# A change to a kernel

A Trainium2 kernel in Tile. Each change is traced through the code before it is run; then its result is given, and at the end why.

## The inputs

From the reference program:

~~~python
D_MODEL = 1024
BATCH = 1
SEQ = 512
DEPTH = 2
BLOCK_Q = 128
EPS = 1e-6
NEG_INF = -1e30
ROPE_THETA = 10000.0
MLA_HEADS = 8
MLA_Q_RANK = 256
MLA_KV_RANK = 128
MLA_NOPE = 64
MLA_ROPE = 32
MLA_QK = MLA_NOPE + MLA_ROPE
MLA_V = 64
SB_HEADS = 8
SB_DIM = 64
SB_WIDTH = SB_HEADS * SB_DIM
FOX_HEADS = 16
FOX_DIM = 64
FOX_WIDTH = FOX_HEADS * FOX_DIM
D_FF = ((8 * D_MODEL // 3 + 255) // 256) * 256
EVEN_IN = MLA_Q_RANK + MLA_KV_RANK + MLA_ROPE + 3 * SB_WIDTH
EVEN_OUT = MLA_HEADS * MLA_V + SB_WIDTH
ODD_IN = 3 * FOX_WIDTH + FOX_HEADS
ODD_OUT = FOX_WIDTH
DEPTH_2 = 1
N_MEM = 256
MLSTM_HEADS = 4
MLSTM_HEAD_DIM = D_MODEL // MLSTM_HEADS
MLSTM_DIM = MLSTM_HEADS * MLSTM_HEAD_DIM
MLSTM_CHUNK = 128
CONV_WIDTH = 4
SGU_GROUPS = 8
SGU_GROUP_DIM = D_MODEL // SGU_GROUPS
SGU_DIM = SGU_GROUPS * SGU_GROUP_DIM
SGU_CHUNK = 128
N_BRANCH = 2
IN_WIDTHS = (2 * MLSTM_DIM, MLSTM_DIM, MLSTM_DIM, MLSTM_HEADS, MLSTM_HEADS, SGU_DIM, SGU_DIM, N_BRANCH * D_MODEL)
def setup_inputs(seed=0):
    out = dict(first_inputs(seed))
    for name, value in second_inputs(seed + 1).items():
        if name != "x":
            out[name + "_2"] = value
    return out
def setup_inputs(seed=0):
    import zlib
    import numpy as np
    out = dict(_drawn_inputs(seed))
    spreads = {}
    factors = {'l0_mla_q_a_norm': 3.482,
     'l0_mla_q_norm': 2.677,
     'l0_mla_k_norm': 2.927,
     'norm_mix_g_2': 4.083,
     'b_gate_2': 8.0,
     'conv_b_2': 35.214,
     'mh_norm_g_2': 8.0,
     'sgu_norm_g_2': 5.923,
     'b_s_2': 5.2,
     'norm_x_g_2': 8.0,
     'norm_mem_g_2': 8.0,
     'norm_moe_g_2': 3.078,
     'b_rg_2': 29.988,
     'b_re_2': 19.912,
     'norm_f_g_2': 7.947}
    for name, (base, spread) in spreads.items():
        noise = np.random.default_rng([zlib.crc32(name.encode()), seed]).standard_normal(out[name].shape)
        drawn = base * np.exp(spread * noise) if base else spread * noise
        out[name] = __import__('jax').numpy.asarray(drawn.astype(out[name].dtype))
    for name, factor in factors.items():
        out[name] = (out[name] * factor).astype(out[name].dtype)
    return out
~~~

## The kernel

This version passes the check below. Parts that the changes do not touch are left out, as marked.

~~~python
from contextlib import ExitStack
import concourse.bass as bass
import concourse.tile as tile
from concourse import mybir
F32 = mybir.dt.float32
F32R = mybir.dt.float32r
BF = mybir.dt.bfloat16
I32 = mybir.dt.int32
U32 = mybir.dt.uint32
AF = mybir.ActivationFunctionType
ALU = mybir.AluOpType
AX = mybir.AxisListType
PSUM = bass.MemoryType.PSUM
D = 1024
S = 512
EPS = 1e-6
class K:
    def __init__(self, ctx, tc, a, o):
        self.ctx, self.tc, self.nc, self.a, self.o = ctx, tc, tc.nc, a, o
        nc = tc.nc
        e = ctx.enter_context
        self.const = e(tc.tile_pool(name="const", bufs=1))
        self.tmp = e(tc.tile_pool(name="tmp", bufs=2))
        self.wstack = e(ExitStack())
        self.act = self.wstack.enter_context(tc.tile_pool(name="act", bufs=1))
        self.wp = self.wstack.enter_context(tc.tile_pool(name="wp", bufs=1))
        self.ps = e(tc.tile_pool(name="ps", bufs=4, space=PSUM))
        self.pt = e(tc.tile_pool(name="pt", bufs=2, space=PSUM))
        self.pa = e(tc.tile_pool(name="pa", bufs=2, space=PSUM))
        c = self.const
        i = c.tile([128, 128], I32, name="jp")
        nc.gpsimd.iota(i[:], pattern=[[1, 128]], base=0, channel_multiplier=-1)
        self.jp = i
        self.ident = c.tile([128, 128], F32, name="ident")
        nc.vector.tensor_scalar(self.ident[:], i[:], 0.0, None, op0=ALU.is_equal)
        self.identb = c.tile([128, 128], BF, name="identb")
        nc.vector.tensor_scalar(self.identb[:], i[:], 0.0, None, op0=ALU.is_equal)
        self.mask_q = c.tile([128, 128], BF, name="mask_q")
        nc.vector.tensor_scalar(self.mask_q[:], i[:], 0.0, -1e30, op0=ALU.is_gt, op1=ALU.mult)
        self.x = c.tile([128, 4, D], F32, name="x")
    def mark(self, name):
        pass
    def table(self, name):
        self.tc.keep_in_program_order(self.nc.scalar.preload_act_table_set(name))
    def at(self):
        return self.pa.tile([128, 512], F32, name="at", tag="at")
    def mm(self):
        return self.ps.tile([128, 512], F32, name="mm", tag="mm")
    def tr(self):
        return self.pt.tile([128, 512], F32, name="tr", tag="tr")
    def wload(self, src, nk, C):
# ... lines 52 to 54 left out
        for k0 in range(0, nk, kb):
            n = min(kb, nk - k0)
            raw = self.wp.tile([128, 2048], F32, name="raw", tag="raw", bufs=2)
            r3 = raw[:, : n * C].rearrange("p (k c) -> p k c", c=C)
            nc.sync.dma_start(r3, src[:, k0:k0 + n, :])
            for s0 in range(0, n, max(1, kb // 2)):
                m = min(max(1, kb // 2), n - s0)
                hi = self.wp.tile([128, 1024], F32R, name="whi", tag="whi", bufs=4)
                lo = self.wp.tile([128, 1024], F32R, name="wlo", tag="wlo", bufs=4)
# ... lines 64 to 73 left out
    def mm3(self, ps, ahi, alo, bhi, blo, start, stop):
        mt = self.nc.tensor.matmul
        mt(ps, ahi, bhi, start=start, stop=False)
        mt(ps, ahi, blo, start=False, stop=False)
        mt(ps, alo, bhi, start=False, stop=stop)
    def ws(self, src, nk, C, hT, evac, N=512):
        nj = C // 128
        ps = [None] * nj
        for piece in self.wload(src, nk, C):
            for j in range(nj):
                if piece[0][0] == 0:
                    ps[j] = self.mm()
                for k, hi, lo in piece:
                    bh, bl = hT(k)
                    self.mm3(ps[j][:, :N], hi[:, j * 128:(j + 1) * 128], lo[:, j * 128:(j + 1) * 128], bh, bl, k == 0, k == nk - 1)
                if piece[-1][0] == nk - 1:
                    evac(j, ps[j])
    def ts(self, *args, **kw):
        for _ in self.ts_steps(*args, **kw):
            pass
    def ts_steps(self, src, nk, C, hT, evac, nt=4, first=False, last=False, whole=False):
        ps = [None] * nt
        n = -(-nk // 2)
        sizes = [1] * n
        if whole:
            sizes = [n]
        elif first and n > 2:
            sizes = [3] + [1] * (n - 3)
        elif last and n > 2:
            sizes = [1] * (n - 3) + [3]
        pieces = self.wload(src, nk, C)
        for size in sizes:
            group = [kk for _ in range(size) for kk in next(pieces)]
            for t in range(nt):
                if group[0][0] == 0:
                    ps[t] = self.mm()
                for k, hi, lo in group:
                    ah, al = hT(k)
                    sl = slice(t * 128, (t + 1) * 128)
                    self.mm3(ps[t][:, :C], ah[:, sl], al[:, sl], hi, lo, k == 0, k == nk - 1)
                if group[-1][0] == nk - 1:
                    evac(t, ps[t])
                yield
    def rstd(self, out, ss, n, act=False):
        nc = self.nc
        w = ss.shape[-1]
        P = ss.shape[0]
        v = self.tmp.tile([128, 8], F32, name="rs_v", tag="rs_v")[:P, :w]
        r = self.tmp.tile([128, 8], F32, name="rs_r", tag="rs_r")[:P, :w]
        q = self.tmp.tile([128, 8], F32, name="rs_q", tag="rs_q")[:P, :w]
# ... lines 124 to 138 left out
    def bcast(self, src, n, name, pool=None, tag=None):
        t = (pool or self.tmp).tile([128, n], F32, name=name, tag=tag or name, bufs=1)
        self.nc.gpsimd.dma_start(t[:], bass.AP(tensor=src.tensor, offset=src.offset, ap=[[0, 128], [1, n]]))
        return t
    def norm_tile(self, src, gb, n=D, act=True):
        nc = self.nc
        xn = self.tmp.tile([128, D], F32, name="xn", tag="xn")[:, :n]
        ss = self.tmp.tile([128, 1], F32, name="ss", tag="ss", bufs=4)
        nc.scalar.activation(xn, src, AF.Square, accum_out=ss[:])
        rs = self.tmp.tile([128, 1], F32, name="rs", tag="rs", bufs=4)
        self.rstd(rs[:], ss[:], n, act)
        nc.vector.scalar_tensor_tensor(xn, src, rs[:], gb, op0=ALU.mult, op1=ALU.mult)
        return xn
    def split_out(self, ps, hi, lo):
        self.nc.scalar.copy(hi, ps)
        self.nc.vector.tensor_tensor(out=lo, in0=ps, in1=hi.bitcast(F32), op=ALU.subtract)
    def to_T(self, src, nk, hi, lo, t):
        nc = self.nc
        for k0 in range(0, nk, 4):
            m = min(4, nk - k0)
            pt = self.tr()
            for k in range(m):
                nc.tensor.transpose(pt[:, k * 128:(k + 1) * 128], src[:, (k0 + k) * 128:(k0 + k + 1) * 128], self.ident[:])
            p3 = pt[:, : m * 128].rearrange("p (k c) -> p k c", c=128)
            self.split_out(p3, hi[:, k0:k0 + m, t * 128:(t + 1) * 128], lo[:, k0:k0 + m, t * 128:(t + 1) * 128])
    def new_T(self, nk=8, N=512):
        hi = self.act.tile([128, nk, N], F32R, name="hThi", tag="hThi")
        lo = self.act.tile([128, nk, N], F32R, name="hTlo", tag="hTlo")
        return hi, lo
    def norm_T(self, gb, act=True):
        hi, lo = self.new_T()
        with self.tc.high_priority(offset=500):
            for t in range(4):
                xn = self.norm_tile(self.x[:, t, :], gb[:], act=act)
                self.to_T(xn, 8, hi, lo, t)
        return lambda k: (hi[:, k], lo[:, k])
    def ffn(self, g, wgu, wdn):
        nc = self.nc
        gb = self.bcast(g, D, "gb")
        with self.tc.tile_pool(name="ff", bufs=1) as fp:
            def pair():
                return (fp.tile([128, 512], F32R, name="fhi", tag="fhi", bufs=13),
                        fp.tile([128, 512], F32R, name="flo", tag="flo", bufs=13))
            w0 = []
            for k0 in (0, 4):
                raw = self.wp.tile([128, 2048], F32, name="raw", tag="raw", bufs=2)
# ... lines 185 to 190 left out
            for (b0, b1) in ((0, 6), (6, 11)):
                hs = []
                for b in range(b0, b1):
                    pg = {}
                    def evac(j, ps):
                        if j < 2:
                            sg = fp.tile([128, 512], F32, name="sg", tag="sg", bufs=3)
                            nc.scalar.activation(sg[:], ps[:], AF.Silu)
                            pg[j] = sg
                            return
                        sg = pg[j - 2]
                        hi, lo = pair()
                        nc.vector.tensor_tensor(out=sg[:], in0=sg[:], in1=ps[:], op=ALU.mult)
                        nc.scalar.copy(hi[:], sg[:])
                        nc.vector.tensor_tensor(out=lo[:], in0=sg[:], in1=hi[:].bitcast(F32), op=ALU.subtract)
                        hs.append((hi, lo))
# ... lines 207 to 220 left out
                for half in range(2):
                    def evac2(t, ps):
                        xs = self.x[:, t, half * 512:(half + 1) * 512]
                        nc.vector.tensor_tensor(out=xs, in0=xs, in1=ps[:], op=ALU.add)
                    self.ts(wdn[half][:, 2 * b0:2 * b1, :], nk, 512, lambda k: (hs[k][0][:], hs[k][1][:]), evac2, last=b0 > 0 and half == 1)
    def copy(self, i, out, src):
        if i % 2:
            self.nc.vector.tensor_copy(out, src)
        else:
            self.nc.scalar.copy(out, src)
    def attn_pair(self, pool, kp, q, k, v, ohi, olo):
        nc = self.nc
        po = self.mm()
        for i in range(4):
            n = (i + 1) * 128
            for h in range(2):
                ps = self.at()
                nc.tensor.matmul(ps[:, :n], q(h)[:kp, i * 128:n], k(h)[:kp, :n], start=True, stop=False)
                nc.tensor.matmul(ps[:, i * 128:n], self.identb[:], self.mask_q[:], start=False, stop=True)
                nm = pool.tile([128, 1], F32, name="nm", tag="nm", bufs=4)
                nc.vector.tensor_reduce(out=nm[:], in_=ps[:, :n], op=ALU.max, axis=AX.X, negate=True)
                p = pool.tile([128, 512], F32, name="p", tag="p", bufs=3)
                l = pool.tile([128, 1], F32, name="l", tag="l", bufs=4)
                nc.scalar.activation(p[:, :n], ps[:, :n], AF.Exp, bias=nm[:], accum_out=l[:])
                nc.vector.reciprocal(l[:], l[:])
                nc.vector.tensor_scalar(p[:, :n], p[:, :n], l[:], None, op0=ALU.mult)
                pt = self.tr()
                for b in range(i + 1):
                    nc.tensor.transpose(pt[:, b * 128:(b + 1) * 128], p[:, b * 128:(b + 1) * 128], self.ident[:])
                pT = pool.tile([128, 512], F32, name="pT", tag="pT", bufs=3)
                self.copy(i + h, pT[:, :n], pt[:, :n])
                for b in range(i + 1):
                    nc.tensor.matmul(po[h * 64:(h + 1) * 64, i * 128:n], v(h, b), pT[:, b * 128:(b + 1) * 128], start=b == 0, stop=b == i)
        self.split_out(po[:], ohi, olo)
    def sb_head(self, pool, q, k, v, po):
        nc = self.nc
        sps = {}
        for kb in (3, 2, 1, 0):
            n = 512 - kb * 128
            z = self.mm()
            nc.tensor.matmul(z[:, :n], k[:, kb * 128:(kb + 1) * 128], q[:, kb * 128:], start=True, stop=False)
            nc.tensor.matmul(z[:, :128], self.identb[:], self.mask_s[:], start=False, stop=True)
            sp = pool.tile([128, 512], F32, name="sp", tag="sp", bufs=5)
            nc.scalar.activation(sp[:, :n], z[:, :n], AF.Abs)
# ... lines 265 to 268 left out
            for b in range(3, kb, -1):
                nc.tensor.matmul(z[:, (b - kb) * 128:n], self.nones[:], sps[b][:, :512 - b * 128], start=False, stop=False, skip_group_check=True)
            nc.tensor.matmul(z[:, :n], self.ntri[:], sp[:, :n], start=False, stop=True, skip_group_check=True)
            a = pool.tile([128, 512], F32, name="a", tag="a", bufs=4)
            nc.scalar.activation(a[:, :n], z[:, :n], AF.Exp)
# ... lines 274 to 276 left out
    def sincos(self, pool, pos, keep):
        nc = self.nc
        pi32 = pool.tile([128, 4], I32, name="pos_i")
        nc.sync.dma_start(pi32[:], pos[0].rearrange("(t p) -> p t", p=128))
        pf = pool.tile([128, 4], F32, name="pos_f")
        nc.vector.tensor_copy(pf[:], pi32[:])
        inv = pool.tile([128, 16], F32, name="inv")
        for i, f in enumerate(INV_FREQ):
            nc.gpsimd.memset(inv[:, i:i + 1], f)
        ang = pool.tile([128, 4, 16], F32, name="ang")
        for t in range(4):
            nc.vector.tensor_scalar(ang[:, t], inv[:], pf[:, t:t + 1], None, op0=ALU.mult)
        n = pool.tile([128, 4, 16], F32, name="ang_n")
# ... lines 290 to 294 left out
        cos = keep.tile([128, 4, 16], F32, name="cos")
        sin = keep.tile([128, 4, 16], F32, name="sin")
# ... lines 297 to 304 left out
    def rope(self, pool, x, t, H):
# ... lines 306 to 310 left out
        m = [pool.tile([128, H, 16], F32, name=f"rp{i}", tag=f"rp{i}", bufs=2) for i in range(4)]
# ... lines 312 to 317 left out
    def heads_T(self, src, H, w, dst, t):
        nc = self.nc
        for h0 in range(0, H, 4):
            pt = self.tr()
            m = min(4, H - h0)
            for h in range(m):
                nc.tensor.transpose(pt[:w, h * 128:(h + 1) * 128], src[:, h0 + h, :], self.ident[:])
            self.copy(t, dst[:w, h0:h0 + m, t * 128:(t + 1) * 128], pt[:w, : m * 128].rearrange("p (h c) -> p h c", c=128))
    def even(self):
        with ExitStack() as self.ectx:
            self.even_()
    def even_(self):
        nc, a, tc = self.nc, self.a, self.tc
        ex = tc.tile_pool
        hT = self.norm_T(self.bcast(a["l0_attn_norm"], D, "gb"), act=False)
# ... lines 333 to 336 left out
        self.mask_s = c.tile([128, 128], BF, name="mask_s")
        nc.vector.tensor_scalar(self.mask_s[:], self.jp[:], 0.0, -1e30, op0=ALU.is_le, op1=ALU.mult)
        self.ntri = c.tile([128, 128], F32, name="ntri")
        nc.vector.tensor_scalar(self.ntri[:], self.jp[:], 0.0, -1.0, op0=ALU.is_le, op1=ALU.mult)
        self.nones = c.tile([128, 128], F32, name="nones")
        nc.vector.memset(self.nones[:], -1.0)
        self.table("natural_log_exp_and_others")
        with ex(name="e_act", bufs=1) as ea:
            sq = ea.tile([128, 4, 512], F32, name="sb_q")
            sk = ea.tile([128, 4, 512], F32, name="sb_k")
            sv = ea.tile([128, 4, 512], F32, name="sb_v")
            mq = ea.tile([128, 8, 512], F32, name="mla_q")
            mk = ea.tile([128, 8, 512], F32, name="mla_k")
            mv = ea.tile([128, 4, 512], F32, name="mla_v")
            with ex(name="e_pre", bufs=1) as ep:
# ... lines 352 to 356 left out
                cqh = ep.tile([128, 2, 512], F32R, name="cqh")
                cql = ep.tile([128, 2, 512], F32R, name="cql")
                ckh = ep.tile([128, 1, 512], F32R, name="ckh")
                ckl = ep.tile([128, 1, 512], F32R, name="ckl")
                kr = ep.tile([128, 4, 32], F32, name="kr")
                krs = ep.tile([128, 4], F32, name="krs")
                krr = ep.tile([128, 4, 96], F32, name="krr")
                self.mark("e.A")
                def ev_a(t, ps):
                    pj = ep.tile([128, 416], F32, name="pj", tag="pj", bufs=2)
                    nc.scalar.copy(pj[:], ps[:, :416])
                    self.to_T(self.norm_tile(pj[:, :256], qag[:], 256), 2, cqh, cql, t)
                    self.to_T(self.norm_tile(pj[:, 256:384], kvg[:], 128), 1, ckh, ckl, t)
                    scr = ep.tile([128, 32], F32, name="scr", tag="scr", bufs=2)
                    nc.scalar.activation(scr[:], pj[:, 384:], AF.Square, accum_out=krs[:, t:t + 1])
                    nc.vector.tensor_tensor(out=krr[:, t, 64:], in0=pj[:, 384:], in1=kg[:, 64:], op=ALU.mult)
                    self.rope(ep, krr[:, t:t + 1, :], t, 1)
                self.ts(a["w_a"], 8, 416, hT, ev_a, first=True)
                self.mark("e.MLAprep")
                def ev_sq(j, ps):
                    if j % 2:
                        nc.vector.tensor_scalar(sq[:, j, :], ps[:], 0.125, None, op0=ALU.mult)
                    else:
                        nc.scalar.mul(sq[:, j, :], ps[:], 0.125)
                self.ws(a["w_sbk"], 8, 512, hT, lambda j, ps: self.copy(j, sk[:, j, :], ps[:]))
                for g in range(2):
                    def ev_uq(t, ps):
                        x = ep.tile([128, 4, 96], F32, name="qtm", tag="qtm", bufs=3)
                        sc = ep.tile([128, 4, 96], F32, name="qsc", tag="qsc", bufs=2)
                        ss = ep.tile([128, 4], F32, name="ss4", tag="ss4", bufs=2)
                        p3 = ps[:, :384].rearrange("p (h d) -> p h d", d=96)
                        nc.scalar.activation(sc[:], p3, AF.Square)
                        nc.scalar.copy(x[:], p3)
                        nc.vector.tensor_reduce(out=ss[:], in_=sc[:], op=ALU.add, axis=AX.X)
                        self.rstd(ss[:], ss[:], 96, True)
                        nc.gpsimd.tensor_tensor(out=x[:], in0=x[:], in1=qg[:, None, :].to_broadcast([128, 4, 96]), op=ALU.mult)
                        nc.vector.tensor_tensor(out=x[:], in0=x[:], in1=ss[:, :, None].to_broadcast([128, 4, 96]), op=ALU.mult)
                        self.rope(ep, x[:], t, 4)
                        self.heads_T(x, 4, 96, mq[:, 4 * g:4 * g + 4], t)
                    self.ts(a["w_uq"][g], 2, 384, lambda k: (cqh[:, k], cql[:, k]), ev_uq)
                    def ev_kv(t, ps):
                        x = ep.tile([128, 4, 96], F32, name="ktm", tag="qtm", bufs=3)
                        sc = ep.tile([128, 4, 96], F32, name="ksc", tag="qsc", bufs=2)
                        ss = ep.tile([128, 4], F32, name="ss4", tag="ss4", bufs=2)
                        p3 = ps[:, :256].rearrange("p (h d) -> p h d", d=64)
                        nc.scalar.activation(sc[:, :, :64], p3, AF.Square)
                        nc.scalar.copy(x[:, :, :64], p3)
                        nc.vector.tensor_copy(mv[:, t, g * 256:(g + 1) * 256], ps[:, 256:])
                        nc.vector.tensor_reduce(out=ss[:], in_=sc[:, :, :64], op=ALU.add, axis=AX.X)
                        nc.vector.tensor_scalar(ss[:], ss[:], krs[:, t:t + 1], None, op0=ALU.add)
                        self.rstd(ss[:], ss[:], 96, True)
                        nc.gpsimd.tensor_tensor(out=x[:, :, :64], in0=x[:, :, :64], in1=kg[:, None, :64].to_broadcast([128, 4, 64]), op=ALU.mult)
                        nc.vector.tensor_tensor(out=x[:, :, :64], in0=x[:, :, :64], in1=ss[:, :, None].to_broadcast([128, 4, 64]), op=ALU.mult)
                        nc.gpsimd.tensor_tensor(out=x[:, :, 64:], in0=krr[:, t:t + 1, 64:].to_broadcast([128, 4, 32]), in1=ss[:, :, None].to_broadcast([128, 4, 32]), op=ALU.mult)
                        self.heads_T(x, 4, 96, mk[:, 4 * g:4 * g + 4], t)
                    self.ts(a["w_ukv"][g], 1, 512, lambda k: (ckh[:, k], ckl[:, k]), ev_kv)
                    if g == 0:
                        self.ws(a["w_sbq"], 8, 512, hT, ev_sq)
                    else:
                        self.ts(a["w_sbv"], 8, 512, hT, lambda t, ps: self.copy(t, sv[:, t, :], ps[:]))
            ohi, olo = self.new_T()
            with ex(name="e_at", bufs=1) as ep:
                self.mark("e.attn")
                for pr in range(4):
                    self.attn_pair(ep, 96, lambda h: mq[:, 2 * pr + h, :], lambda h: mk[:, 2 * pr + h, :],
                                   lambda h, b: mv[:, b, (2 * pr + h) * 64:(2 * pr + h + 1) * 64], ohi[:, pr], olo[:, pr])
                    po = self.mm()
                    for h in range(2):
                        hh = 2 * pr + h
                        self.sb_head(ep, sq[h * 64:(h + 1) * 64, pr, :], sk[h * 64:(h + 1) * 64, pr, :], lambda b: sv[:, b, hh * 64:(hh + 1) * 64], po[h * 64:(h + 1) * 64])
                    self.split_out(po[:], ohi[:, 4 + pr], olo[:, 4 + pr])
        self.out_proj(a["l0_w_o"], [ohi[:, k] for k in range(8)], [olo[:, k] for k in range(8)])
    def odd(self):
        nc, a, tc = self.nc, self.a, self.tc
        self.table("natural_log_exp_and_others")
        hT = self.norm_T(self.bcast(a["l1_attn_norm"], D, "gb"))
        with tc.tile_pool(name="o_act", bufs=1) as oa:
            v = oa.tile([128, 4, D], F32, name="fv")
            dec = oa.tile([128, 4, 16], F32, name="dec")
            ndec = oa.tile([128, 4, 16], F32, name="ndec")
            gq = oa.tile([128, 1], F32, name="gq")
            gk = oa.tile([128, 1], F32, name="gk")
# ... lines 439 to 443 left out
            for b in range(2):
                t = oa.tile([128, 8, 66], F32, name=f"tm{b}")
# ... lines 446 to 449 left out
            for b in range(2):
                self.ts(a["w_fv"][b], 8, 512, hT, lambda t, ps: self.copy(t, v[:, t, b * 512:(b + 1) * 512], ps[:]), first=b == 0)
            with tc.tile_pool(name="o_f", bufs=1) as of:
                fb = of.tile([16, 1], F32, name="fb")
                nc.sync.dma_start(fb[:], a["l1_fox_f_bias"].rearrange("(d o) -> d o", o=1))
                z = of.tile([16, 512], F32, name="fz")
                e = of.tile([16, 512], F32, name="fe")
                one = of.tile([16, 512], F32, name="fone")
# ... lines 458 to 472 left out
            oh1 = oa.tile([128, 4, 512], F32R, name="oh1")
            ol1 = oa.tile([128, 4, 512], F32R, name="ol1")
            oh2 = oa.tile([128, 4, 512], F32R, name="oh2")
            ol2 = oa.tile([128, 4, 512], F32R, name="ol2")
            with tc.tile_pool(name="o_at", bufs=1) as ep:
                qk = {}
                def proj(b):
                    for n in "qk":
                        qk[n, b] = ep.tile([128, 4, 512], F32, name="f" + n, tag="f" + n, bufs=2)
                    def ev(t, ps):
                        x = tm[t % 2]
                        ss = ep.tile([128, 8], F32, name="ss8", tag="ss8", bufs=2)
                        p3 = ps[:].rearrange("p (h d) -> p h d", d=64)
                        nc.scalar.activation(x[:, :, :64], p3, AF.Square)
                        nc.vector.tensor_reduce(out=ss[:], in_=x[:, :, :64], op=ALU.add, axis=AX.X)
                        self.rstd(ss[:], ss[:], 64, True)
                        nc.vector.tensor_tensor(out=x[:, :, :64], in0=p3, in1=ss[:, :, None].to_broadcast([128, 8, 64]), op=ALU.mult)
                        hs = slice(b * 4, b * 4 + 4)
                        nc.gpsimd.tensor_copy(x[:, 0:4, 64:65], dec[:, t, hs][:, :, None])
                        nc.gpsimd.tensor_copy(x[:, 4:8, 65:66], ndec[:, t, hs][:, :, None])
                        for i, (n, gg) in enumerate((("q", gq), ("k", gk))):
                            pt = self.tr()
                            for h in range(4):
                                nc.tensor.transpose(pt[:66, h * 128:(h + 1) * 128], x[:, 4 * i + h, :], self.ident[:])
                            dst = qk[n, b][:66, :, t * 128:(t + 1) * 128]
                            src = pt[:66, :].rearrange("p (h c) -> p h c", c=128)
                            if (t + i) % 2:
                                nc.vector.tensor_scalar(dst, src, gg[:66], None, op0=ALU.mult)
                            else:
                                nc.scalar.mul(dst, src, gg[:66])
                    return self.ts_steps(a["w_fqk"][b], 8, 512, hT, ev, whole=True)
                def attn(b, oh, ol, fill=None):
                    for p in range(2):
                        if fill:
                            next(fill)
                            next(fill)
                        self.attn_pair(ep, 66, lambda h: qk["q", b][:, 2 * p + h, :], lambda h: qk["k", b][:, 2 * p + h, :],
                                       lambda h, kb: v[:, kb, (4 * b + 2 * p + h) * 64:(4 * b + 2 * p + h + 1) * 64],
                                       oh[:, 2 * (b % 2) + p], ol[:, 2 * (b % 2) + p])
                self.mark("o.proj0")
                for _ in proj(0):
                    pass
                self.mark("o.attn0")
                attn(0, oh1, ol1, proj(1))
                self.mark("o.attn1")
                attn(1, oh1, ol1, proj(2))
                self.mark("o.attn2")
                attn(2, oh2, ol2, proj(3))
                attn(3, oh2, ol2)
            self.out_proj(a["l1_w_o"], [oh1[:, k] for k in range(4)] + [oh2[:, k] for k in range(4)], [ol1[:, k] for k in range(4)] + [ol2[:, k] for k in range(4)])
    def mixer(self):
        nc, a, tc = self.nc, self.a, self.tc
# ... lines 525 to 528 left out
        hT = self.norm_T(self.bcast(a["m_norm_mix"], D, "gb"))
        with tc.tile_pool(name="m_act", bufs=1) as ma:
            qT = ma.tile([128, 4, 8, 128], F32, name="qT")
            kT = ma.tile([128, 4, 8, 128], F32, name="kT")
            v = ma.tile([128, 4, 4, 257], F32, name="va")
            vb = ma.tile([128, 4, D], F32, name="vb")
            C = ma.tile([128, 4, 2, 257], F32, name="C")
            cols = ma.tile([128, 4, 16], F32, name="cols")
            dcol = ma.tile([128, 16], F32, name="dcol")
            cw = ma.tile([128, 16, 4], F32, name="cw")
            cb = ma.tile([128, 16], F32, name="cb")
            nsel = ma.tile([4, 4, 128], F32, name="nsel")
            G = ma.tile([4, 512], F32, name="G")
            mask_t = ma.tile([128, 128], BF, name="mask_t")
# ... lines 543 to 548 left out
            for blk in range(2):
                self.ts(a["m_w_v"][blk], 8, 512, hT, lambda t, ps: self.copy(t, v[:, t, 2 * blk:2 * blk + 2, :256], ps[:].rearrange("p (h d) -> p h d", d=256)), first=blk == 0)
            with tc.tile_pool(name="m_if", bufs=1) as mi:
                bi = mi.tile([4, 1], F32, name="bi")
                bf = mi.tile([4, 1], F32, name="bf")
                nc.sync.dma_start(bi[:], a["m_b_if"][0, 0:4].rearrange("(d o) -> d o", o=1))
                nc.sync.dma_start(bf[:], a["m_b_if"][0, 4:8].rearrange("(d o) -> d o", o=1))
                ig = mi.tile([4, 512], F32, name="ig")
                z = mi.tile([4, 512], F32, name="zf")
                b = mi.tile([4, 512], F32, name="bcum")
                rs = mi.tile([4, 512], F32, name="reset")
                zero = mi.tile([4, 512], F32, name="zero")
                R = mi.tile([128, 512], F32, name="R")
                m = mi.tile([4, 8], F32, name="m")
                dg = mi.tile([4, 4, 4], F32, name="dg")
                sel = mi.tile([4, 4], F32, name="sel")
                ones = mi.tile([4, 128], F32, name="ones4")
# ... lines 566 to 573 left out
                def ev_if(j, ps):
# ... lines 575 to 588 left out
                    for c in range(4):
                        sl = slice(c * 128, (c + 1) * 128)
                        e = slice(c * 128 + 127, c * 128 + 128)
                        nG = mi.tile([4, 1], F32, name="nG", tag="nG", bufs=2)
# ... lines 593 to 598 left out
                    dd = mi.tile([4, 4, 4], F32, name="dd")
                    tt(out=dd[:], in0=dg[:, 0:1, :].to_broadcast([4, 4, 4]), in1=sel[:, :, None].to_broadcast([4, 4, 4]), op=ALU.mult)
                    pd = self.tr()
                    nc.tensor.matmul(pd[:, :16], ones[:], dd[:].rearrange("p h c -> p (h c)"), start=True, stop=True)
                    nc.vector.tensor_copy(dcol[:], pd[:, :16])
                    pt = self.tr()
                    for c in range(4):
                        nc.tensor.transpose(pt[:, c * 128:(c + 1) * 128], R[:, c * 128:(c + 1) * 128], self.ident[:])
                    nc.scalar.copy(cols[:].rearrange("p c (q h) -> p c q h", h=4), pt[:].rearrange("p (c q h) -> p c q h", q=4, h=32)[:, :, :, :4])
                    nc.vector.tensor_scalar(cols[:, :, 12:16], cols[:, :, 12:16], 0.0625, None, op0=ALU.mult)
                self.ws(a["m_w_if"], 8, 128, hT, ev_if)
            self.table("exp_and_others")
            mw = tc.tile_pool(name="m_w", bufs=1)
            self.mark("m.conv")
            with mw as mp:
                def conv(dst, blk):
                    def ev(j, ps):
                        T = blk * 4 + j
                        f = T % 8
                        ac = mp.tile([128, 512], F32, name="ac", tag="ac", bufs=2)
                        nc.scalar.activation(ac[:], ps[:], AF.Identity, scale=cw[:, T, 3:4], bias=cb[:, T:T + 1])
                        for i in (1, 2, 3):
                            stt(ac[:, i:], ps[:, :512 - i], cw[:, T, 3 - i:4 - i], ac[:, i:], op0=ALU.mult, op1=ALU.add)
                        th = mp.tile([128, 512], F32, name="th", tag="th", bufs=2)
                        nc.scalar.activation(th[:], ac[:], AF.Tanh)
                        stt(dst[:, :, f, :], th[:].rearrange("p (c t) -> p c t", t=128), 1.0, ac[:].rearrange("p (c t) -> p c t", t=128), op0=ALU.add, op1=ALU.mult)
                    self.ws(a["m_w_qk"][blk], 8, 512, hT, ev)
# ... lines 626 to 630 left out
                for c in range(4):
                    num = mp.tile([128, 4, 257], F32, name="num", tag="num", bufs=1)
                    ss = mp.tile([128, 4], F32, name="mss", tag="mss", bufs=2)
                    for h in range(4):
                        pe = self.at()
                        nc.tensor.matmul(pe[:, :128], nsel[:, h, :], G[:, c * 128:(c + 1) * 128], start=True, stop=False)
                        nc.tensor.matmul(pe[:, :128], self.identb[:], mask_t[:], start=False, stop=True)
                        E = mp.tile([128, 128], F32, name="E", tag="E", bufs=3)
                        nc.scalar.activation(E[:], pe[:, :128], AF.Exp, bias=cols[:, c, h:h + 1])
# ... lines 640 to 643 left out
                        pn = self.at()
                        nc.tensor.matmul(pn[:, :257], E[:], v[:, c, h, :], start=True, stop=True)
                        if c:
                            pq = self.at()
# ... lines 648 to 653 left out
                        if c < 3:
# ... lines 655 to 657 left out
                            kw = mp.tile([128, 256], F32, name="kw", tag="kw", bufs=2)
                            nc.scalar.mul(kw[:], pk[:, :256], cols[:, c, 12 + h:13 + h])
                            for d in range(2):
                                pc = self.tr()
                                nc.tensor.matmul(pc[:, :257], kw[:, d * 128:(d + 1) * 128], v[:, c, h, :], start=True, stop=True)
                                if c:
                                    stt(C[:, h, d, :], C[:, h, d, :], dcol[:, 4 * h + c:4 * h + c + 1], pc[:, :257], op0=ALU.mult, op1=ALU.add)
                                else:
                                    nc.vector.tensor_copy(C[:, h, d, :], pc[:, :257])
                        sq = mp.tile([128, 256], F32, name="msq", tag="kw", bufs=2)
                        nc.scalar.activation(sq[:], num[:, h, :256], AF.Square, accum_out=ss[:, h:h + 1])
                    r = mp.tile([128, 4], F32, name="mr", tag="mr", bufs=2)
                    r2 = mp.tile([128, 4], F32, name="mr2", tag="mr2", bufs=2)
# ... lines 671 to 681 left out
                def gelu2(x, ps, th):
                    nc.scalar.copy(x, ps)
                    nc.scalar.activation(th, ps, AF.Square)
                    nc.vector.tensor_scalar(th, th, 0.044715, 1.0, op0=ALU.mult, op1=ALU.add)
                    tt(out=th, in0=th, in1=x, op=ALU.mult)
                    nc.scalar.activation(th, th, AF.Tanh, scale=0.7978845608028654)
                    stt(x, th, 1.0, x, op0=ALU.add, op1=ALU.mult)
                self.mark("m.sv")
                for blk in range(2):
                    def ev_sv(t, ps):
                        th = mp.tile([128, 512], F32, name="th", tag="th", bufs=2)
                        gelu2(vb[:, t, blk * 512:(blk + 1) * 512], ps[:], th[:])
                    self.ts(a["m_w_sv"][blk], 8, 512, hT, ev_sv)
                self.mark("m.sgu")
                sgg = self.bcast(a["m_sgu_norm"], D, "gb")
                for t in range(4):
                    xs = vb[:, t, :]
                    sc = self.tmp.tile([128, D], F32, name="xn", tag="xn")
                    s1 = mp.tile([128, 1], F32, name="sgs", tag="sgs", bufs=2)
                    s2 = mp.tile([128, 1], F32, name="sgr", tag="sgr", bufs=2)
# ... lines 702 to 705 left out
                wsT = mp.tile([128, 8, 128], F32, name="wsT", tag="num", bufs=1)
                bs = ma.tile([128, 8], F32, name="bsT")
# ... lines 708 to 710 left out
                mk = mp.tile([128, 128], F32, name="keep", tag="E", bufs=3)
                nc.vector.tensor_scalar(mk[:], self.jp[:], 0.0, None, op0=ALU.is_ge)
                g.tensor_tensor(out=wsT[:], in0=wsT[:], in1=mk[:, None, :].to_broadcast([128, 8, 128]), op=ALU.mult)
                for gr in range(8):
                    pm = self.at()
                    vs = vb[:, :, gr * 128:(gr + 1) * 128]
                    nc.tensor.matmul(pm[:], wsT[:, gr, :], vs, start=True, stop=True)
                    nc.scalar.activation(vs, pm[:].rearrange("p (c d) -> p c d", d=128), AF.Identity, bias=bs[:, gr:gr + 1], scale=0.25)
                self.mark("m.u")
                for blk in range(2):
                    def ev_u(t, ps):
                        th = mp.tile([128, 512], F32, name="th", tag="th", bufs=2)
                        x = mp.tile([128, 512], F32, name="ux", tag="ac", bufs=2)
                        gelu2(x[:], ps[:], th[:])
                        vs = vb[:, t, blk * 512:(blk + 1) * 512]
                        tt(out=vs, in0=vs, in1=x[:], op=ALU.mult)
                    self.ts(a["m_w_u"][blk], 8, 512, hT, ev_u)
                def gate(w, dst, bias):
                    for blk in range(2):
                        if bias is not None:
                            gb = self.bcast(bias[blk * 512:(blk + 1) * 512], 512, *(("gb2", mp) if blk else ("gb",)))
                        def ev(t, ps):
                            th = mp.tile([128, 512], F32, name="th", tag="th", bufs=2)
                            if bias is None:
                                nc.scalar.activation(th[:], ps[:], AF.Tanh, scale=0.5)
                            else:
                                tt(out=th[:], in0=ps[:], in1=gb[:], op=ALU.add)
                                nc.scalar.activation(th[:], th[:], AF.Tanh, scale=0.5)
                            d = dst(t)[:, blk * 512:(blk + 1) * 512]
                            stt(d, th[:], 1.0, d, op0=ALU.add, op1=ALU.mult)
# ... lines 741 to 752 left out
    def cross(self):
# ... lines 754 to 756 left out
        with tc.tile_pool(name="x_act", bufs=1) as xa:
            kT = xa.tile([128, 8, 256], F32, name="xkT")
            v = xa.tile([128, 2, D], F32, name="xv")
            qT = xa.tile([128, 8, 512], F32, name="xqT")
            mh = xa.tile([128, 8, 256], F32R, name="mTh")
            ml = xa.tile([128, 8, 256], F32R, name="mTl")
            mem = xa.tile([128, 2, D], F32, name="mem")
# ... lines 764 to 778 left out
            for h in range(4):
                po = [self.mm(), self.mm()]
                for i in range(4):
# ... lines 782 to 784 left out
                    nm = xa.tile([128, 1], F32, name="xnm", tag="xnm", bufs=4)
                    nc.vector.tensor_reduce(out=nm[:], in_=ps[:, :256], op=ALU.max, axis=AX.X, negate=True)
                    nc.vector.tensor_scalar(nm[:], nm[:], 0.0625, None, op0=ALU.mult)
                    p = xa.tile([128, 256], F32, name="xp", tag="xp", bufs=5)
                    l = xa.tile([128, 1], F32, name="xl", tag="xl", bufs=4)
# ... lines 790 to 795 left out
                    pT = xa.tile([128, 256], F32, name="xpT", tag="xp", bufs=5)
# ... lines 797 to 803 left out
    def piece(self):
# ... lines 805 to 809 left out
        if i % (n1 + n2) < n1:
            t = self.ring1.tile([128, 2, D], F32, name="r1", tag="r1", bufs=n1)
        else:
            t = self.ring2.tile([128, 2, D], F32, name="r2", tag="r2", bufs=n2)
# ... lines 814 to 822 left out
    def expert_regs(self, j):
        sl = (lambda b: self.regs[0:1, b + j:b + j + 1]) if isinstance(j, int) else (lambda b: self.regs[0:1, b:b + 16][:, bass.ds(j, 1)])
        sp = [mybir.EngineType.SP]
        return (self.nc.values_load(sl(1), engines=sp, min_val=0, max_val=15),
                self.nc.values_load(sl(17), engines=sp, min_val=0, max_val=1))
    def load_one(self, t, reg, r):
        src, k0 = (self.a["e_w13"], 2 * r) if r < 4 else (self.a["e_w2"], 2 * r - 8)
        s = src[bass.ds(reg[0], 1), k0:k0 + 2, :, bass.ds(reg[1], 1), :].rearrange("a k p b f -> p (a k b) f")
        self.nc.sync.dma_start(t[:], s)
    def prefetch(self, n1, n2):
        self.n1, self.n2 = n1, n2
        self.pieces = []
        self.next_piece = 0
        self.order = [(p, r) for p in range(8) for r in range(12)] + [(None, r) for r in range(6)] + [(p, r) for p in range(8, 16) for r in range(12)]
        self.ring1 = self.ctx.enter_context(self.tc.tile_pool(name="ring1", bufs=1, side="right"))
        for i in range(n1):
            self.piece()
    def moe(self):
# ... lines 841 to 844 left out
        ts = nc.vector.tensor_scalar
        red = nc.vector.tensor_reduce
        e = self.ctx.enter_context
        gb = self.bcast(a["e_norm"], D, "gb")
        T, E = 64, 32
        self.wstack.close()
        ma = e(tc.tile_pool(name="moe_a", bufs=1, side="right"))
        self.ring2 = e(tc.tile_pool(name="ring2", bufs=1))
        for i in range(self.n2):
            self.piece()
        hh = ma.tile([128, 4, D], F32R, name="hh")
        hl = ma.tile([128, 4, D], F32R, name="hl")
        code = ma.tile([128, 4, E], F32, name="code")
        gate = ma.tile([128, 4, E], F32, name="gate")
        ohb = ma.tile([128, 16, E + 1], BF, name="ohb")
        regs = ma.tile([128, 33], I32, name="regs")
        self.regs = regs
        tot = ma.tile([128, E], F32, name="tot")
        io = ma.tile([128, 128], F32, name="io")
        g.iota(io[:], pattern=[[1, 128]], base=0, channel_multiplier=0, allow_small_or_imprecise_dtypes=True)
        with tc.tile_pool(name="moe_r", bufs=1, side="right") as mr:
            def T_(shape, name, dt=F32):
                return mr.tile(shape, dt, name=name)
# ... lines 868 to 871 left out
            L = T_([128, 4, 36], "L")
# ... lines 873 to 890 left out
            def bc(t, n):
                return t[:, :, None].to_broadcast([128, 4, n])
            def first_max(v, n, name):
                m = T_([128, 4], name + "m")
                red(out=m[:], in_=v, op=ALU.max, axis=AX.X)
                q = T_([128, 4, n], name + "q")
                tt(out=q[:], in0=v, in1=bc(m, n), op=ALU.is_equal)
                stt(q[:], q[:], -1000.0, io[:, None, :n].to_broadcast([128, 4, n]), op0=ALU.mult, op1=ALU.add)
                j = T_([128, 4], name + "j")
                red(out=j[:], in_=q[:], op=ALU.min, axis=AX.X)
                ts(j[:], j[:], 1000.0, None, op0=ALU.add)
                tt(out=q[:], in0=io[:, None, :n].to_broadcast([128, 4, n]), in1=bc(j, n), op=ALU.is_equal)
                return m, q
# ... lines 904 to 946 left out
        mp = e(tc.tile_pool(name="moe_w", bufs=1, side="right", reuse_waits="tile"))
        def hidden(pg, pu, gs):
            sg = mp.tile([128, 512], F32, name="sg", tag="sgm", bufs=1)
            nc.scalar.activation(sg[:], pg[:], AF.Silu)
            stt(sg[:], sg[:], gs[:], pu[:], op0=ALU.mult, op1=ALU.mult)
            pt = self.tr()
            for f in range(4):
                nc.tensor.transpose(pt[:, f * 128:(f + 1) * 128], sg[:, f * 128:(f + 1) * 128], self.ident[:])
            hT = mp.tile([128, 4, 128], F32, name="hT", tag="hT", bufs=1)
            nc.scalar.copy(hT[:].rearrange("p f s -> p (f s)"), pt[:])
            return hT
        def scatter(sg3):
            pt = self.tr()
            for t in range(4):
                nc.tensor.transpose(pt[:, t * 128:(t + 1) * 128], sg3(t), self.ident[:])
            sT = mp.tile([128, 512], F32R, name="sT", tag="sT", bufs=2)
            nc.scalar.activation(sT[:], pt[:], AF.Sign)
            gs = mp.tile([128, 1], F32, name="gs", tag="gs", bufs=4)
            red(out=gs[:], in_=pt[:], op=ALU.add, axis=AX.X)
            return sT, gs
        def split_y(py):
            yh = mp.tile([128, D], F32R, name="yh", tag="yh", bufs=1)
            yl = mp.tile([128, D], F32R, name="yl", tag="yl", bufs=1)
            for i in range(2):
                sl = slice(i * 512, (i + 1) * 512)
                self.split_out(py[i][:], yh[:, sl], yl[:, sl])
            return yh, yl
        def combine(parts):
            for t in range(4):
                for i in range(2):
                    ps = self.tr()
                    sl = slice(i * 512, (i + 1) * 512)
                    n = len(parts)
                    for q, (sT, yh, yl) in enumerate(parts):
                        s_ = sT[:, t * 128:(t + 1) * 128]
                        nc.tensor.matmul(ps[:], s_, yh[:, sl], start=q == 0, stop=False)
                        nc.tensor.matmul(ps[:], s_, yl[:, sl], start=False, stop=q == n - 1)
                    xs = self.x[:, t, sl]
                    tt(out=xs, in0=xs, in1=ps[:], op=ALU.add)
        def gather(sel):
            xe = mp.tile([128, 8, 256], F32, name="xe", tag="xe", bufs=2)
            for k0 in range(0, 8, 2):
                ps = self.at()
                for k in range(2):
                    for t in range(4):
                        o = ps[:, k * 256:(k + 1) * 256]
                        ks = slice((k0 + k) * 128, (k0 + k + 1) * 128)
                        nc.tensor.matmul(o, hh[:, t, ks], sel(t), start=t == 0, stop=False)
                        nc.tensor.matmul(o, hl[:, t, ks], sel(t), start=False, stop=t == 3)
                self.copy(k0 // 2, xe[:, k0:k0 + 2, :], ps[:].rearrange("p (k s) -> p k s", s=256))
            return xe
        def one_block(j, weights):
            oh = mp.tile([128, E + 1], F32, name="oh_j", tag="oh_j", bufs=1)
            nc.vector.tensor_copy(oh[:, None, :], ohb[:, bass.ds(j, 1), :])
            pr_ = mp.tile([128, 4, E], F32, name="pr_j", tag="pr_j", bufs=1)
            cj = mp.tile([128, 4], F32, name="c_j", tag="c_j", bufs=1)
            gj = mp.tile([128, 4], F32, name="g_j", tag="g_j", bufs=1)
# ... lines 1004 to 1009 left out
            sel = mp.tile([128, 4, 128], F32R, name="sel_j", tag="sel", bufs=1)
            sg = mp.tile([128, 4, 128], F32, name="selg_j", tag="selg", bufs=1)
            tt(out=sel[:], in0=cj[:, :, None].to_broadcast([128, 4, 128]), in1=io[:, None, :].to_broadcast([128, 4, 128]), op=ALU.is_equal)
            tt(out=sg[:], in0=sel[:].bitcast(F32), in1=gj[:, :, None].to_broadcast([128, 4, 128]), op=ALU.mult)
            xs = mp.tile([128, 2, 512], F32, name="xs_j", tag="yh", bufs=1)
# ... lines 1015 to 1021 left out
            xe = mp.tile([128, 8, 128], F32, name="xe_j", tag="xe", bufs=2)
# ... lines 1023 to 1042 left out
        def further():
            tmp = mp.tile([128, 20, E], F32, name="ov", tag="yl", bufs=1)
# ... lines 1045 to 1064 left out
        def take():
            w = self.pieces.pop(0)
            return w
        for Q in range(8):
            self.mark(f"moe{Q}")
            es = slice(4 * Q, 4 * Q + 4)
            sel = mp.tile([128, 4, 4, T], F32R, name="sel", tag="sel", bufs=1)
# ... lines 1072 to 1074 left out
            for pr in range(2):
                sg = mp.tile([128, 4, 2, T], F32, name="selg", tag="selg", bufs=1)
# ... lines 1077 to 1100 left out
                def static(r):
                    w = take()
                    self.piece()
                    return w
# ... lines 1105 to 1107 left out
        with tc.For_i(1, n_over, 1) as j:
            reg = self.expert_regs(j)
            def dynamic(r):
                w = self.ring2.tile([128, 2, D], F32, name="r2", tag="r2", bufs=self.n2)
                self.load_one(w, reg, r)
                return w
            one_block(j, dynamic)
    def final(self, out):
        nc = self.nc
        gb = self.bcast(self.a["norm_f"], D, "gb")
        o3 = out[0].rearrange("(t p) d -> t p d", p=128)
        ss = self.tmp.tile([128, 4], F32, name="fss", tag="fss", bufs=1)
        for t in range(4):
            scr = self.tmp.tile([128, D], F32, name="xn", tag="xn")
# ... lines 1122 to 1131 left out
    def out_proj(self, w, hi, lo):
        self.mark("out_proj")
        for half in range(2):
            def ev(t, ps):
                xs = self.x[:, t, half * 512:(half + 1) * 512]
                self.nc.vector.tensor_tensor(out=xs, in0=xs, in1=ps[:], op=ALU.add)
            self.ts(w[half], 8, 512, lambda k: (hi[k], lo[k]), ev, last=half == 1)
TWO_PI = 6.283185307179586
PI_LO = 3.1415925
ROUND = 12582912.0
CW = [6.28125, 0.0019350051879882812, 3.0199159819e-07]
INV_FREQ = [1.0, 0.5623413324356079, 0.3162277638912201, 0.17782793939113617, 0.10000000149011612, 0.05623413249850273,
# ... lines 1144 to 1148 left out
    def blk(m, c):
        k, f = m.shape
        return np.ascontiguousarray(m.reshape(k // 128, 128, f // c, c).transpose(2, 1, 0, 3))
# ... lines 1152 to 1220 left out
def kernel(**inputs):
    import numpy as np
    import concourse.bacc as bacc
    from concourse.bass_utils import run_bass_kernel_spmd
    arrays = pack({n: np.asarray(v) for n, v in inputs.items()})
    nc = bacc.Bacc("TRN2", target_bir_lowering=False, num_devices=1)
    a = {n: nc.dram_tensor(n, v.shape, mybir.dt.from_np(v.dtype), kind="ExternalInput").ap() for n, v in arrays.items()}
    out = nc.dram_tensor("out", (1, S, D), F32, kind="ExternalOutput").ap()
    with tile.TileContext(nc) as tc, ExitStack() as ctx:
        build(ctx, tc, a, out)
    r = run_bass_kernel_spmd(nc, [arrays], core_ids=[0])
    return r.results[0]["out"]
~~~

## The check

Each version is built for the chip and then run in the instruction-level simulator with its race detector on. The run must end, and the outputs must be finite and agree with the reference within bounds. A version can fail by a data race, a semaphore race, a deadlock, NaN or inf, wrong values, a read of memory that it has not written, or a refusal by the build. The simulator fills memory that was never written with NaN and refuses most reads of bytes that still belong to an earlier tile. Tile gives a tile its slot at its first write; tiles of one tag take their slots in the order in which the code first writes them, while other ready work may be reordered; a deadlock over slots is found when the kernel is built.

## Change 1, to the kernel above

~~~diff
--- before.py
+++ after.py
@@ -447,8 +447,10 @@
                 nc.gpsimd.memset(t[:, 0:4, 65:66], 1.0)
                 nc.gpsimd.memset(t[:, 4:8, 64:65], 1.0)
                 tm.append(t)
-            for b in range(2):
-                self.ts(a["w_fv"][b], 8, 512, hT, lambda t, ps: self.copy(t, v[:, t, b * 512:(b + 1) * 512], ps[:]), first=b == 0)
+            def vproj(b, **kw):
+                return self.ts_steps(a["w_fv"][b], 8, 512, hT, lambda t, ps: self.copy(t, v[:, t, b * 512:(b + 1) * 512], ps[:]), **kw)
+            for _ in vproj(0, first=True):
+                pass
             with tc.tile_pool(name="o_f", bufs=1) as of:
                 fb = of.tile([16, 1], F32, name="fb")
                 nc.sync.dma_start(fb[:], a["l1_fox_f_bias"].rearrange("(d o) -> d o", o=1))
@@ -501,21 +503,21 @@
                             else:
                                 nc.scalar.mul(dst, src, gg[:66])
                     return self.ts_steps(a["w_fqk"][b], 8, 512, hT, ev, whole=True)
-                def attn(b, oh, ol, fill=None):
+                def attn(b, oh, ol, *fill):
                     for p in range(2):
-                        if fill:
-                            next(fill)
-                            next(fill)
                         self.attn_pair(ep, 66, lambda h: qk["q", b][:, 2 * p + h, :], lambda h: qk["k", b][:, 2 * p + h, :],
                                        lambda h, kb: v[:, kb, (4 * b + 2 * p + h) * 64:(4 * b + 2 * p + h + 1) * 64],
                                        oh[:, 2 * (b % 2) + p], ol[:, 2 * (b % 2) + p])
+                        for f in fill:
+                            for _ in range(2):
+                                next(f)
                 self.mark("o.proj0")
                 for _ in proj(0):
                     pass
                 self.mark("o.attn0")
                 attn(0, oh1, ol1, proj(1))
                 self.mark("o.attn1")
-                attn(1, oh1, ol1, proj(2))
+                attn(1, oh1, ol1, vproj(1, whole=True), proj(2))
                 self.mark("o.attn2")
                 attn(2, oh2, ol2, proj(3))
                 attn(3, oh2, ol2)
~~~

### Trace

1. The hunks in order.
 - Hunk 1: the loop over both halves of `a["w_fv"]` becomes a generator maker `vproj(b, **kw)`. Only `vproj(0, first=True)` is drained at the old place. This touches `v` (`fv`, [128, 4, 1024]), tags `raw`, `whi`, `wlo` in `self.wp`, PSUM tag `mm`, and `hT`.
 - Hunk 2a: `attn(b, oh, ol, *fill)` now takes several generators. It advances each by two steps after each `attn_pair` instead of before it.
 - Hunk 2b: `attn(1, ...)` receives `vproj(1, whole=True)` and `proj(2)`. This touches the same weight tags, `mm`, and the `fq`/`fk` tags (bufs=2).

2. Does `vproj` bind the right half? `b` is now a parameter of `vproj`, so the lambda `self.copy(t, v[:, t, b * 512:(b + 1) * 512], ps[:])` keeps b = 1 however late it runs. The keywords `first` and `whole` both exist in `ts_steps`. The naming is sound.

3. Is the second half of `v` written before it is read? `attn` reads columns `(4 * b + 2 * p + h) * 64`.
 - b=0 reads columns 0..255 and b=1 reads 256..511, all from `vproj(0)`.
 - b=2 starts at 512, which `vproj(1)` writes.
 - With `whole=True`, `sizes = [n]` gives one group and `for t in range(nt)` yields four times, each time after `evac(t, ps[t])`. `attn(1)` makes 2 trips of 2 `next` calls, which is 4.
 In program order all four copies stand before `attn(2)`, so no unwritten read arises. `next` is never called a fifth time, so no StopIteration arises either.

4. Do the moved `next` calls starve the projections? `proj(1)` is advanced 2 + 2 times inside `attn(0)` and is complete before `attn(1)` reads `qk["q", 1]`. The same holds for `proj(2)` before `attn(2)` and `proj(3)` before `attn(3)`. With bufs=2 in `fq` and `fk`, `qk["q", 2]` takes the slot of `qk["q", 0]`, last read in `attn(0)`, which is earlier in the code. These tags are in order.

5. Is `hT` still valid so late? `hThi`/`hTlo` have one slot each in `self.act`. The code shown in `odd` calls `new_T` only through `norm_T`, and the attention outputs are `oh1`..`ol2` in `oa`. `proj(3)` reads `hT` later than `vproj(1)` does. The lifetime holds.

6. How many weight slots does one `whole` generator hold? C = 512 and nk = 8, so n = 4, `sizes = [4]`, and `group = [kk for _ in range(size) for kk in next(pieces)]` pulls all pieces before the first matmul. The weight is 8 × 512 = 4096 columns, and a `whi` tile is [128, 1024], so at least 4 `whi` and 4 `wlo` tiles are needed. The tags have `bufs=4`. Lines of `wload` are left out, but the tile sizes and counts here are printed. One `whole` generator therefore fills both tags. Every t reads the whole group: `for k, hi, lo in group` runs for t = 0, 1, 2 and 3, so none of the four can be released until the t = 3 matmuls are done.

7. `attn(0)`, with a single generator: after pair p=0, `proj(1)` fills 4 `whi` and 4 `wlo`, runs t=0 and 1, then the pair p=1 is emitted, then t=2 and 3. `attn_pair` uses `mm`, `at`, `tr` and `ep` tiles and no weight tag. Each `ps[t] = self.mm()` is evacuated in its own step, so `mm` turns over. Nothing waits on later code for a weight slot, and this part closes.

8. `attn(1)`, p=0, with `fill = (vproj(1), proj(2))`. The code emits, with W1..W4 for the `whi` tiles of `vproj(1)` and W5..W8 for those of `proj(2)`:
 - the attention pair p=0;
 - `vproj(1)` writes W1..W4 and runs t=0 and t=1, each with a new `mm` tile;
 - `proj(2)` writes W5..W8, then runs its t=0 and t=1, each with a new `mm` tile;
 - the attention pair p=1, with its own `po = self.mm()`;
 - `vproj(1)` t=2 and t=3, reading W1..W4 again;
 - `proj(2)` t=2 and t=3, reading W5..W8.
 With four slots, W5 needs a slot that one of W1..W4 gives up. All four still have the t=2 and t=3 readers of `vproj(1)`, which stand later in the code than W5's write.

9. Can the scheduler bring `vproj(1)` t=2 forward and so free W1? Other ready work may be reordered, so program order alone does not settle this. The tile that t=2 writes comes from tag `mm`, and tiles of one tag are first written in code order. The `mm` order here is: `vproj(1)` t0, t1, `proj(2)` t0, t1, `po` of pair p=1, `vproj(1)` t2, t3, `proj(2)` t2, t3. So the first matmul of `vproj(1)` t=2 must follow the first matmul of `proj(2)` t=0. That one is `mt(ps, ahi, bhi, start=start, stop=False)` with k=0, whose `bhi` is W5. The chain is: W5's write → release of one of W1..W4 → `vproj(1)` t=2 and t=3 → their `mm` tiles → first write of the `mm` tile of `proj(2)` t=0 → W5's write. That is a closed cycle.

10. Could spare `mm` slots open it? `mm` has 4 bufs, but the link that closes the cycle is the order of first writes, not a count of free banks. The `wlo` tag's own four slots are held in the same way. Could W5 instead overwrite W1 early and give wrong values? A slot is released only after all accessors of its tile, the later t=2 and t=3 matmuls included, so the outcome is a wait and not a corrupted operand.

11. The remaining places. `raw` (bufs=2) is consumed piece by piece inside `wload`; its conversion lines are left out and are not needed here. `attn(2)` with `proj(3)` has one generator again, like step 7. The added copies into `v` go to SBUF from PSUM through `self.copy` on ScalarE or VectorE, both of which the Trainium skill's PSUM page lists as readers of PSUM. No new tag or tile size appears, so space does not grow.

12. Weighing: reads of `v`, `qk` and `hT` are all ordered. The one fault is that two `whole` generators, each holding all four `whi` and all four `wlo` slots over its four steps, are interleaved two steps at a time. The cycle of step 9 does not depend on timing, so it stands on every schedule. The forecast is that the build finds a deadlock over slots in `attn(1)`.

Verdict before the run: it deadlocks (chance of passing: 4 in 100).

### Result

The version deadlocked.

~~~text
DeadlockException: Deadlock detected!
Tile gb_10464 (needed by I-10465, InstDMACopy from kernel.py::141) is waiting for a slot of tag 'gb' (without tag= or offset=, a tile's tag is its name) of pool 'tmp' (bufs=1); all of that tag's slots are held by gb_8085.
Tile whi_6584 (needed by I-6586, InstTensorCopy from kernel.py::65) is waiting for a slot of tag 'whi' (without tag= or offset=, a tile's tag is its name) of pool 'wp' (bufs=4); all of that tag's slots are held by whi_6512, whi_6516, whi_6522, whi_6526.
Tile raw_7162 (needed by I-7163, InstDMACopy from kernel.py::59) is waiting for a slot of tag 'raw' (without tag= or offset=, a tile's tag is its name) of pool 'wp' (bufs=2); all of that tag's slots are held by raw_6582, raw_6592.
Tile p_6761 (needed by I-6763, InstActivation from kernel.py::244) is waiting for a slot of tag 'p' (without tag= or offset=, a tile's tag is its name) of pool 'o_at' (bufs=3); all of that tag's slots are held by p_6714, p_6729, p_6744.
Tile at_6792 (needed by I-6793, InstMatmult from kernel.py::238) is waiting for a slot of tag 'at' (without tag= or offset=, a tile's tag is its name) of pool 'pa' (bufs=2); all of that tag's slots are held by at_6756, at_6773.
If the tiles on a line above must be live at the same time, raise bufs= for their tag or give some of them another tag.
  line 1231, in kernel: with tile.TileContext(nc) as tc, ExitStack() as ctx:
~~~

## Trying a fix

Steps 8 and 9 found this: `whi_6584` is W5 of `proj(2)`, and its four holders `whi_6512`, `whi_6516`, `whi_6522`, `whi_6526` are W1..W4 of `vproj(1)`. The repair must finish `vproj(1)` before `proj(2)` starts, still between attention pairs.

~~~diff
--- before.py
+++ after.py
@@ -505,11 +505,11 @@
                     return self.ts_steps(a["w_fqk"][b], 8, 512, hT, ev, whole=True)
                 def attn(b, oh, ol, *fill):
+                    steps = (None for f in fill for _ in f)
                     for p in range(2):
                         self.attn_pair(ep, 66, lambda h: qk["q", b][:, 2 * p + h, :], lambda h: qk["k", b][:, 2 * p + h, :],
                                        lambda h, kb: v[:, kb, (4 * b + 2 * p + h) * 64:(4 * b + 2 * p + h + 1) * 64],
                                        oh[:, 2 * (b % 2) + p], ol[:, 2 * (b % 2) + p])
-                        for f in fill:
-                            for _ in range(2):
-                                next(f)
+                        for _ in range(2 * len(fill)):
+                            next(steps)
                 self.mark("o.proj0")
                 for _ in proj(0):
~~~

In `attn(1)` all four steps of `vproj(1)` now follow pair 0 and all four of `proj(2)` follow pair 1, so the last readers of W1..W4 precede W5 in code order. Eight `next` calls meet eight yields; with one generator the split stays 2 + 2, and without one nothing is called. No tile or size is added. The remaining risk is a second fault hidden behind the deadlock, in the left-out lines; it looks small. Chance of passing: 94 in 100.

The patched version passed the check.

The pass confirms that running the two generators one after the other removes the deadlock; the patched version was not run on a chip. It cures the fault. It gives up the interleaving of `vproj(1)` with `proj(2)` inside `attn(1)`: each now fills the gap after one pair, while the deferral of `vproj(1)` and the order of attention first are kept. Finishing `vproj(1)` first is not the only possible repair, although the try says that the repair must do so. Eight `whi` and eight `wlo` slots would give W5..W8 slots of their own, but only if other tiles gave up the SBUF space they need; that was not tried.

## Why change 1 failed

The deciding rule is the check's stated one: tiles of one tag are first written in code order, while other ready work may be reordered. Through the shared `mm` tag it keeps the later steps of the earlier generator behind the first step of the next, so its weights cannot be released early. Before the change each `attn` call had at most one fill generator, which protected these same `ts_steps` lines.

On a chip. The build stops while the instructions are being ordered, so no program exists and nothing reaches a chip.

The trace in hindsight. Steps 8 and 9 decided it: the emission order, and the `mm` order that stops `vproj(1)` t=2 from moving ahead. Step 6 holds when recounted. The result settles step 9's question whether reordering could free a slot, and step 10's whether the outcome is a wait. The `wlo` tag of step 10 is not in the message. Steps 6 and 11 touched the left-out lines of `wload`; the printed tile sizes sufficed for the count. The pass of the patched version showed no second fault behind the deadlock.

To carry over. When generators that keep slots of one tag across yields are interleaved, add up the tiles live together against `bufs`. If the sum is larger, check whether a dependency or the first-write order of another shared tag keeps the earlier generator's last readers from running first.
